# Staging of the next block's scale and shift columns in a small buffer for the output-projection stages

A Trainium2 kernel in raw Bass, reviewed for correctness before it was run.

## The reference

~~~python
import math, functools
import jax, jax.numpy as jnp
from jax import lax
import numpy as np
D_MODEL = 1024
BATCH = 1
SEQ = 128
DEPTH = 2
DEC_BATCH = 1
DEC_SEQ = 512
PAST_LEN = 256
GRID_W = 64
N_EVEN = (DEPTH + 1) // 2
N_ODD = DEPTH // 2
MIX_W = D_MODEL
HALF_W = MIX_W // 2
H_A = 4
DV_A = HALF_W // H_A
DK_A = DV_A // 2
GATE_RANK = 16
GLA_TAU = 16.0
GLA_CHUNK = 64
HD_B = 128
H_B = HALF_W // HD_B
KV_B = H_B // 2
HY_W = HALF_W
FILT_EMB = 33
FILT_BANDS = (FILT_EMB - 1) // 2
FILT_HID = 64
HY_MIN_DECAY = math.log(1e-2) / 1.5
HY_MAX_DECAY = math.log(1e-2) / 0.3
H_D = 4
V_D = HALF_W // H_D
NOPE_D = V_D
ROPE_D = NOPE_D // 2
Q_RANK = D_MODEL // 4
KV_RANK = D_MODEL // 8
FFN_H = -(-8 * D_MODEL // (3 * 256)) * 256
ROPE_THETA = 10000.0
Q_BLOCK = 128
EPS = 1e-6
EVEN_SIZES = [H_A * DK_A, H_A * DK_A, H_A * DV_A, H_A * DV_A, GATE_RANK, GATE_RANK, H_B * HD_B, KV_B * HD_B, KV_B * HD_B]
EVEN_SPLITS = [int(s) for s in np.cumsum(EVEN_SIZES)[:-1]]
IN_EVEN = sum(EVEN_SIZES)
ODD_SIZES = [3 * HY_W, Q_RANK, KV_RANK, ROPE_D]
ODD_SPLITS = [int(s) for s in np.cumsum(ODD_SIZES)[:-1]]
IN_ODD = sum(ODD_SIZES)
kernel_name = 'hybrid_diffusion_prefix_trunk_step'
def rms_norm(x, eps=EPS):
    xf = x.astype(jnp.float32)
    return (xf * lax.rsqrt(jnp.mean(xf * xf, axis=-1, keepdims=True) + eps)).astype(x.dtype)
def modulate(x, shift, scale):
    return rms_norm(x) * (1.0 + scale) + shift
def adaln(cvec, w_mod_l, b_mod_l):
    m = jax.nn.silu(cvec) @ w_mod_l + b_mod_l
    return jnp.split(m[:, None, :], 6, axis=-1)
def axial_rope_tables(n_tokens, dim):
    rows = n_tokens // GRID_W
    row = jnp.broadcast_to(jnp.arange(rows, dtype=jnp.float32)[:, None], (rows, GRID_W)).reshape(n_tokens)
    col = jnp.broadcast_to(jnp.arange(GRID_W, dtype=jnp.float32)[None, :], (rows, GRID_W)).reshape(n_tokens)
    n_freq = dim // 4
    inv = ROPE_THETA ** (-jnp.arange(n_freq, dtype=jnp.float32) / n_freq)
    ang = jnp.concatenate([row[:, None] * inv, col[:, None] * inv], axis=-1)
    return jnp.cos(ang), jnp.sin(ang)
def apply_rope(x, cos, sin):
    x1, x2 = jnp.split(x, 2, axis=-1)
    c = cos[None, :, None, :]
    s = sin[None, :, None, :]
    return jnp.concatenate([x1 * c - x2 * s, x1 * s + x2 * c], axis=-1).astype(x.dtype)
def block_attention(q, k, v, scale):
    B, Lq, H, dq = q.shape
    G = k.shape[2]
    rep = H // G
    dv = v.shape[-1]
    nb = Lq // Q_BLOCK
    qb = q.reshape(B, nb, Q_BLOCK, G, rep, dq).transpose(1, 0, 2, 3, 4, 5)
    def attend(qi):
        s = jnp.einsum('bqgrd,bkgd->bgrqk', qi, k, preferred_element_type=jnp.float32) * scale
        p = jax.nn.softmax(s, axis=-1).astype(v.dtype)
        return jnp.einsum('bgrqk,bkge->bqgre', p, v)
    o = lax.map(attend, qb)
    return o.transpose(1, 0, 2, 3, 4, 5).reshape(B, Lq, H, dv)
def gla_chunked(q, k, v, log_a, s0):
    B, L, H, dk = q.shape
    dv = v.shape[-1]
    n_chunks = L // GLA_CHUNK
    def chunks(t):
        return t.astype(jnp.float32).reshape(B, n_chunks, GLA_CHUNK, H, t.shape[-1]).transpose(1, 0, 3, 2, 4)
    xs = (chunks(q * dk ** -0.5), chunks(k), chunks(v), chunks(log_a))
    causal = jnp.tril(jnp.ones((GLA_CHUNK, GLA_CHUNK), dtype=bool))[:, :, None]
    def step(state, inp):
        qc, kc, vc, ac = inp
        b = jnp.cumsum(ac, axis=2)
        diff = b[:, :, :, None, :] - b[:, :, None, :, :]
        decay = jnp.exp(jnp.where(causal, diff, -jnp.inf))
        scores = jnp.einsum('bhid,bhjd,bhijd->bhij', qc, kc, decay)
        o = jnp.einsum('bhij,bhje->bhie', scores, vc) + jnp.einsum('bhid,bhde->bhie', qc * jnp.exp(b), state)
        b_last = b[:, :, -1:, :]
        new_state = state * jnp.exp(b_last[:, :, 0, :])[..., None] + jnp.einsum('bhjd,bhje->bhde', kc * jnp.exp(b_last - b), vc)
        return new_state, o
    s_fin, o = lax.scan(step, s0.astype(jnp.float32), xs)
    return o.transpose(1, 0, 3, 2, 4).reshape(B, L, H, dv), s_fin
def short_conv3(x, w, b):
    xp = jnp.pad(x, ((0, 0), (1, 1), (0, 0)))
    return xp[:, :-2] * w[0] + xp[:, 1:-1] * w[1] + xp[:, 2:] * w[2] + b
def implicit_filters(n_tokens, wf1, bf1, freq, wf2, bf2, wf3):
    t = jnp.linspace(0.0, 1.0, n_tokens, dtype=jnp.float32)[:, None]
    w = 2.0 * math.pi * jnp.arange(n_tokens, dtype=jnp.float32)[:, None] / n_tokens
    f = jnp.linspace(1e-4, FILT_BANDS - 1, FILT_BANDS, dtype=jnp.float32)[None, :]
    z = jnp.concatenate([t, jnp.cos(f * w), -jnp.sin(f * w)], axis=-1).astype(wf1.dtype)
    hid = jnp.sin(freq * (z @ wf1 + bf1))
    hid = jnp.sin(freq * (hid @ wf2 + bf2))
    filt = (hid @ wf3).astype(jnp.float32)
    deltas = jnp.abs(jnp.linspace(HY_MIN_DECAY, HY_MAX_DECAY, HY_W, dtype=jnp.float32))
    decay = jnp.exp(-t * deltas)
    return filt * jnp.concatenate([decay, decay], axis=-1)
def long_conv_bidir(u, filt):
    L = u.shape[1]
    n = 2 * L
    h_f, h_b = jnp.split(filt, 2, axis=-1)
    g = jnp.concatenate([h_f, jnp.zeros((1, HY_W), jnp.float32), jnp.flip(h_b[1:], axis=0)], axis=0)
    G = jnp.fft.rfft(g, axis=0)
    U = jnp.fft.rfft(u.astype(jnp.float32), n=n, axis=1)
    y = jnp.fft.irfft(U * G[None], n=n, axis=1)[:, :L]
    return y.astype(u.dtype)
def swiglu(h, w_in, w_out):
    g, u = jnp.split(h @ w_in, 2, axis=-1)
    return (jax.nn.silu(g) * u) @ w_out
def even_mixer(h, w_in, w_gf, b_gf, w_gb, b_gb, g_norm, g_q, g_k, w_out, ctx=None, rope=None):
    B, L, _ = h.shape
    q_a, k_a, v_a, r_a, z_f, z_b, q_g, k_g, v_g = jnp.split(h @ w_in, EVEN_SPLITS, axis=-1)
    q_a = q_a.reshape(B, L, H_A, DK_A)
    k_a = k_a.reshape(B, L, H_A, DK_A)
    v_a = v_a.reshape(B, L, H_A, DV_A)
    log_f = (jax.nn.log_sigmoid((z_f @ w_gf + b_gf).astype(jnp.float32)) / GLA_TAU).reshape(B, L, H_A, DK_A)
    log_b = (jax.nn.log_sigmoid((z_b @ w_gb + b_gb).astype(jnp.float32)) / GLA_TAU).reshape(B, L, H_A, DK_A)
    if ctx is None:
        s_f0 = jnp.zeros((B, H_A, DK_A, DV_A), jnp.float32)
        s_b0 = jnp.zeros((B, H_A, DK_A, DV_A), jnp.float32)
    else:
        s_f0, s_b0 = ctx[0], ctx[1]
    o_fw, s_f = gla_chunked(q_a, k_a, v_a, log_f, s_f0)
    o_bw, s_b = gla_chunked(jnp.flip(q_a, 1), jnp.flip(k_a, 1), jnp.flip(v_a, 1), jnp.flip(log_b, 1), s_b0)
    o_bw = jnp.flip(o_bw, 1)
    o_a = (rms_norm(o_fw + o_bw) * g_norm).astype(h.dtype) * jax.nn.silu(r_a).reshape(B, L, H_A, DV_A)
    o_a = o_a.reshape(B, L, HALF_W)
    q_g = rms_norm(q_g.reshape(B, L, H_B, HD_B)) * g_q
    k_g = rms_norm(k_g.reshape(B, L, KV_B, HD_B)) * g_k
    v_g = v_g.reshape(B, L, KV_B, HD_B)
    if ctx is None:
        keys, vals = k_g, v_g
        new_state = (s_f, s_b, k_g, v_g)
    else:
        cos, sin = rope
        q_g = apply_rope(q_g, cos, sin)
        keys = jnp.concatenate([ctx[2].astype(h.dtype), apply_rope(k_g, cos, sin)], axis=1)
        vals = jnp.concatenate([ctx[3].astype(h.dtype), v_g], axis=1)
        new_state = None
    o_g = block_attention(q_g, keys, vals, HD_B ** -0.5).reshape(B, L, HALF_W)
    return jnp.concatenate([o_a, o_g], axis=-1) @ w_out, new_state
def odd_mixer(h, w_in, w_conv, b_conv, skip, wf1, bf1, freq, wf2, bf2, wf3, g_q, w_qb, g_kv, w_kvb, w_out, ctx=None, rope=None):
    B, L, _ = h.shape
    u_hy, cq, ckv, kpe = jnp.split(h @ w_in, ODD_SPLITS, axis=-1)
    x0, x1, v = jnp.split(short_conv3(u_hy, w_conv, b_conv), 3, axis=-1)
    filt = implicit_filters(L, wf1, bf1, freq, wf2, bf2, wf3)
    gv = x1 * v
    y_hy = x0 * (long_conv_bidir(gv, filt) + gv * skip)
    q = ((rms_norm(cq) * g_q) @ w_qb).reshape(B, L, H_D, NOPE_D + ROPE_D)
    q_nope, q_pe = jnp.split(q, [NOPE_D], axis=-1)
    ckv = rms_norm(ckv) * g_kv
    if ctx is None:
        ckv_all, kpe_all = ckv, kpe
        new_state = (ckv, kpe)
    else:
        cos, sin = rope
        q_pe = apply_rope(q_pe, cos, sin)
        kpe_lat = apply_rope(kpe[:, :, None, :], cos, sin)[:, :, 0, :]
        ckv_all = jnp.concatenate([ctx[0].astype(h.dtype), ckv], axis=1)
        kpe_all = jnp.concatenate([ctx[1].astype(h.dtype), kpe_lat], axis=1)
        new_state = None
    Lk = ckv_all.shape[1]
    kv = (ckv_all @ w_kvb).reshape(B, Lk, H_D, NOPE_D + V_D)
    k_nope, vals = jnp.split(kv, [NOPE_D], axis=-1)
    keys = jnp.concatenate([k_nope, jnp.broadcast_to(kpe_all[:, :, None, :], (B, Lk, H_D, ROPE_D))], axis=-1)
    qf = jnp.concatenate([q_nope, q_pe], axis=-1)
    o_d = block_attention(qf, keys, vals, (NOPE_D + ROPE_D) ** -0.5).reshape(B, L, HALF_W)
    return jnp.concatenate([y_hy, o_d], axis=-1) @ w_out, new_state
def setup_inputs(seed: int = 0) -> dict:
    key = jax.random.key(seed)
    ks = iter(jax.random.split(key, 64))
    def nrm(shape, scale):
        return jax.random.normal(next(ks), shape, jnp.float32) * scale
    def gain(shape):
        return 1.0 + nrm(shape, 0.05)
    d = D_MODEL
    return {
        'x_prompt': nrm((BATCH, SEQ, d), 1.0),
        'x_sample': nrm((DEC_BATCH, DEC_SEQ, d), 1.0),
        'state_gla_fwd': nrm((DEC_BATCH, N_EVEN, H_A, DK_A, DV_A), 0.5),
        'state_gla_bwd': nrm((DEC_BATCH, N_EVEN, H_A, DK_A, DV_A), 0.5),
        'cache_gqa_k': nrm((DEC_BATCH, N_EVEN, PAST_LEN, KV_B, HD_B), 1.0),
        'cache_gqa_v': nrm((DEC_BATCH, N_EVEN, PAST_LEN, KV_B, HD_B), 1.0),
        'cache_mla_ckv': nrm((DEC_BATCH, N_ODD, PAST_LEN, KV_RANK), 1.0),
        'cache_mla_kpe': nrm((DEC_BATCH, N_ODD, PAST_LEN, ROPE_D), 1.0),
        'c': nrm((DEC_BATCH, d), 1.0),
        'c_ctx': nrm((d,), 1.0),
        'w_mod': nrm((DEPTH, d, 6 * d), 0.5 * d ** -0.5),
        'b_mod': nrm((DEPTH, 6 * d), 0.02),
        'w_in_even': nrm((N_EVEN, d, IN_EVEN), d ** -0.5),
        'w_gla_gate_f': nrm((N_EVEN, GATE_RANK, H_A * DK_A), GATE_RANK ** -0.5),
        'b_gla_gate_f': nrm((N_EVEN, H_A * DK_A), 0.1),
        'w_gla_gate_b': nrm((N_EVEN, GATE_RANK, H_A * DK_A), GATE_RANK ** -0.5),
        'b_gla_gate_b': nrm((N_EVEN, H_A * DK_A), 0.1),
        'g_gla_norm': gain((N_EVEN, DV_A)),
        'g_gqa_q': gain((N_EVEN, HD_B)),
        'g_gqa_k': gain((N_EVEN, HD_B)),
        'w_out_even': nrm((N_EVEN, MIX_W, d), MIX_W ** -0.5),
        'w_in_odd': nrm((N_ODD, d, IN_ODD), d ** -0.5),
        'w_hy_conv': nrm((N_ODD, 3, 3 * HY_W), 3 ** -0.5),
        'b_hy_conv': nrm((N_ODD, 3 * HY_W), 0.02),
        'hy_skip': nrm((N_ODD, HY_W), 0.5),
        'w_filt1': nrm((N_ODD, FILT_EMB, FILT_HID), FILT_EMB ** -0.5),
        'b_filt1': nrm((N_ODD, FILT_HID), 0.02),
        'filt_freq': gain((N_ODD, FILT_HID)),
        'w_filt2': nrm((N_ODD, FILT_HID, FILT_HID), FILT_HID ** -0.5),
        'b_filt2': nrm((N_ODD, FILT_HID), 0.02),
        'w_filt3': nrm((N_ODD, FILT_HID, 2 * HY_W), 0.1 * FILT_HID ** -0.5),
        'g_mla_q': gain((N_ODD, Q_RANK)),
        'w_mla_qb': nrm((N_ODD, Q_RANK, H_D * (NOPE_D + ROPE_D)), Q_RANK ** -0.5),
        'g_mla_kv': gain((N_ODD, KV_RANK)),
        'w_mla_kvb': nrm((N_ODD, KV_RANK, H_D * (NOPE_D + V_D)), KV_RANK ** -0.5),
        'w_out_odd': nrm((N_ODD, MIX_W, d), MIX_W ** -0.5),
        'w_ffn_in': nrm((DEPTH, d, 2 * FFN_H), d ** -0.5),
        'w_ffn_out': nrm((DEPTH, FFN_H, d), FFN_H ** -0.5),
        'g_final': gain((d,)),
    }
def reference(x_prompt, x_sample, state_gla_fwd, state_gla_bwd, cache_gqa_k, cache_gqa_v, cache_mla_ckv, cache_mla_kpe,
              c, c_ctx, w_mod, b_mod, w_in_even, w_gla_gate_f, b_gla_gate_f, w_gla_gate_b, b_gla_gate_b, g_gla_norm,
              g_gqa_q, g_gqa_k, w_out_even, w_in_odd, w_hy_conv, b_hy_conv, hy_skip, w_filt1, b_filt1, filt_freq,
              w_filt2, b_filt2, w_filt3, g_mla_q, w_mla_qb, g_mla_kv, w_mla_kvb, w_out_odd, w_ffn_in, w_ffn_out, g_final):
    L_s = x_sample.shape[1]
    rope_b = axial_rope_tables(L_s, HD_B)
    rope_d = axial_rope_tables(L_s, ROPE_D)
    c_pre = c_ctx[None, :]
    xc, xs = x_prompt, x_sample
    st_gf, st_gb, st_k, st_v, st_ckv, st_kpe = [], [], [], [], [], []
    for i in range(DEPTH):
        mc = adaln(c_pre, w_mod[i], b_mod[i])
        ms = adaln(c, w_mod[i], b_mod[i])
        hc = modulate(xc, mc[0], mc[1])
        hs = modulate(xs, ms[0], ms[1])
        if i % 2 == 0:
            j = i // 2
            mixer = functools.partial(even_mixer, w_in=w_in_even[j], w_gf=w_gla_gate_f[j], b_gf=b_gla_gate_f[j],
                                      w_gb=w_gla_gate_b[j], b_gb=b_gla_gate_b[j], g_norm=g_gla_norm[j],
                                      g_q=g_gqa_q[j], g_k=g_gqa_k[j], w_out=w_out_even[j])
            oc, st = mixer(hc)
            os_, _ = mixer(hs, ctx=(state_gla_fwd[:, j], state_gla_bwd[:, j], cache_gqa_k[:, j], cache_gqa_v[:, j]), rope=rope_b)
            st_gf.append(st[0])
            st_gb.append(st[1])
            st_k.append(st[2])
            st_v.append(st[3])
        else:
            j = i // 2
            mixer = functools.partial(odd_mixer, w_in=w_in_odd[j], w_conv=w_hy_conv[j], b_conv=b_hy_conv[j],
                                      skip=hy_skip[j], wf1=w_filt1[j], bf1=b_filt1[j], freq=filt_freq[j],
                                      wf2=w_filt2[j], bf2=b_filt2[j], wf3=w_filt3[j], g_q=g_mla_q[j],
                                      w_qb=w_mla_qb[j], g_kv=g_mla_kv[j], w_kvb=w_mla_kvb[j], w_out=w_out_odd[j])
            oc, st = mixer(hc)
            os_, _ = mixer(hs, ctx=(cache_mla_ckv[:, j], cache_mla_kpe[:, j]), rope=rope_d)
            st_ckv.append(st[0])
            st_kpe.append(st[1])
        xc = xc + mc[2] * oc
        xs = xs + ms[2] * os_
        xc = xc + mc[5] * swiglu(modulate(xc, mc[3], mc[4]), w_ffn_in[i], w_ffn_out[i])
        xs = xs + ms[5] * swiglu(modulate(xs, ms[3], ms[4]), w_ffn_in[i], w_ffn_out[i])
    y_prompt = rms_norm(xc) * g_final
    y_sample = rms_norm(xs) * g_final
    new_state_gla_fwd = jnp.stack(st_gf, axis=1)
    new_state_gla_bwd = jnp.stack(st_gb, axis=1)
    new_cache_gqa_k = jnp.stack(st_k, axis=1)
    new_cache_gqa_v = jnp.stack(st_v, axis=1)
    new_cache_mla_ckv = jnp.stack(st_ckv, axis=1)
    new_cache_mla_kpe = jnp.stack(st_kpe, axis=1)
    return (y_prompt, y_sample, new_state_gla_fwd, new_state_gla_bwd, new_cache_gqa_k, new_cache_gqa_v, new_cache_mla_ckv, new_cache_mla_kpe)
_drawn_inputs = setup_inputs
def setup_inputs(seed=0):
    import zlib
    import numpy as np
    out = dict(_drawn_inputs(seed))
    spreads = {}
    factors = {'state_gla_fwd': 8.0,
     'state_gla_bwd': 8.0,
     'cache_gqa_k': 8.0,
     'cache_gqa_v': 6.712,
     'cache_mla_ckv': 8.0,
     'cache_mla_kpe': 8.0,
     'g_gla_norm': 8.0,
     'g_gqa_q': 8.0,
     'b_hy_conv': 8.0,
     'b_filt1': 8.0,
     'filt_freq': 8.0,
     'b_filt2': 8.0,
     'g_mla_q': 8.0}
    for name, (base, spread) in spreads.items():
        noise = np.random.default_rng([zlib.crc32(name.encode()), seed]).standard_normal(out[name].shape)
        drawn = base * np.exp(spread * noise) if base else spread * noise
        out[name] = __import__('jax').numpy.asarray(drawn.astype(out[name].dtype))
    for name, factor in factors.items():
        out[name] = (out[name] * factor).astype(out[name].dtype)
    return out
~~~

## The kernel before

This version passed the check below.

Parts that the change does not touch are left out, as marked.

~~~python
from contextlib import ExitStack
import math
import numpy as np
import concourse.bass as bass
from concourse import mybir
F32 = mybir.dt.float32
F32R = mybir.dt.float32r
I8 = mybir.dt.int8
ACT = mybir.ActivationFunctionType
ALU = mybir.AluOpType
AX = mybir.AxisListType
P = 128
D = 1024
KD = D // P
LS, LP = 512, 128
T = LS + LP
TT = T // P
T1 = 384
T2 = T - T1
TS = T + 2
PAST = 256
NKEY = PAST + T
H_A, DK, DV = 4, 64, 128
HP = H_A // 2
H_B, KV_B, HD = 4, 2, 128
H_D, NOPE, ROPE, V_D = 4, 128, 64, 128
FFN = 2816
NF = FFN // P
GROUPS = (8, 8, 6)
HY = 512
EPS = 1e-6
TAU = 16.0
GRID_W = 64
FILT_EMB = 33
LEVELS = (64, 32, 16, 8, 4, 2, 1)
NPASS = len(LEVELS) + 1
PAIRS = ((0, 2), (2, 4), (4, 5))
IN_EVEN = 2592
IN_ODD = 1984
NMOD = 24
MOD_FIRST = 8
MOD_AT = 3
SHIFT, SCALE, GATE = 0, 8, 16
def host_constants():
# ... lines 45 to 53 left out
    def rope(dim, reps):
# ... lines 55 to 60 left out
        return np.tile(np.concatenate([cs, cs]), (reps, 1)), np.tile(np.concatenate([-sn, sn]), (reps, 1))
# ... lines 62 to 91 left out
VEC = {}
# ... lines 93 to 99 left out
NVEC = _row
U_EVEN = 0
N_EVEN_U = 11
def build_program(nc, i_, o_):
    ctx = ExitStack()
    with ctx:
        def sem(name):
            return ctx.enter_context(nc.semaphore(name))
# ... lines 108 to 112 left out
                at = place[0]
                place[0] = (at + size + 31) // 32 * 32
                assert place[0] <= nc.sbuf_usable_end, (name, place[0])
            sb_at[name] = at
            return nc.alloc_sbuf_tensor_at(name, shape, dt, offset=at)
        x = sb("x", [P, KD, T])
        hh_at = place[0]
        hin_a = [sb(f"in_a_{n}", [P, KD, TS], F32R) for n in ("high", "rest")]
        hlo_at = sb_at["in_a_rest"]
        ident = sb("ident", [P, P])
        ones = sb("ones", [P, P])
        vecs = sb("vecs", [P, NVEC])
        bmod = sb("bmod", [P, 96])
        mod = sb("mod", [P, 2, 48, 2])
        sc = sb("sc", [P, KD, 32])
        modrow = sb("modrow", [P, 256])
        rstd = sb("rstd", [P, 1, T])
        shifted = sb("shifted", [P, 2, 2, 2])
        epst = sb("epst", [P, 1])
        ssq = sb("ssq", [P, T])
        sq = sb("sq", [P, 2, T])
        tmp = sb("tmp", [P, 2, T])
        hbuf = sb("hbuf", [P, 4, T], at=sb_at["sq"])
        perm = sb("perm", [P, 2, P])
        work_at = place[0]
        raw = [sb(f"raw{s}", [P, 2048]) for s in range(2)]
        whi = [sb(f"whi{s}", [P, 2048], F32R) for s in range(2)]
        wlo = [sb(f"wlo{s}", [P, 2048], F32R) for s in range(2)]
        modw = [sb(f"modw{s}", [P, 2048]) for s in range(2)]
        phase_at = place[0]
        phase_end = nc.sbuf_usable_end
        def area(start, end):
            pos = [start]
            def take(name, shape, dt=F32):
                at = pos[0]
                t = sb(name, shape, dt, at=at)
                pos[0] = (at + int(np.prod(shape[1:])) * (1 if dt == I8 else 4) + 31) // 32 * 32
# ... lines 150 to 152 left out
        ta = area(phase_at, phase_end)
        hin_b = [ta(f"in_b_{n}", [P, KD, TS], F32R) for n in ("high", "rest")]
        b_end = sb_at["in_b_rest"] + KD * TS * 4
        tokens = lambda pair: [t[:, :, 2:TS] for t in pair]
        hhi, hlo = tokens(hin_a)
        hhi_b, hlo_b = tokens(hin_b)
        gact = ta("gact", [P, 2, T])
        hidf = ta("hidf", [P, 2, T])
# ... lines 161 to 181 left out
        spilled = nc.dram_tensor("filter_spectrum", [P, 12, HY], F32).ap()
# ... lines 183 to 230 left out
        UW = 644
        CW = UW - 3
# ... lines 233 to 263 left out
        ua = ctx.enter_context(nc.psum_tensor("ua", [P, 3, 512], F32))
        ub = ctx.enter_context(nc.psum_tensor("ub", [P, 3, 512], F32))
        pm = ctx.enter_context(nc.psum_tensor("pm", [P, 512], F32))
        pt = ctx.enter_context(nc.psum_tensor("pt", [P, 512], F32))
# ... lines 268 to 408 left out
        N_FFN_U = sum(GROUPS) + KD * len(GROUPS)
        U_ODD = U_FFN0 + N_FFN_U
        U_OUT1 = U_ODD + 8
        U_FFN1 = U_OUT1 + KD
        U_END = U_FFN1 + N_FFN_U
        JOBS = [(h, b) for h in range(4) for b in range(4)] + [(h, 4) for h in range(4)]
# ... lines 415 to 435 left out
        EVEN_COLS = [(1536, 128), (0, 256), (256, 256), (512, 256), (768, 256), (1024, 256), (1280, 256),
                     (1568, 256), (1824, 256), (2080, 256), (2336, 256)]
        ODD_COLS = [(0, 256), (256, 256), (512, 256), (768, 256), (1024, 256), (1280, 256), (1536, 256), (1792, 256)]
        Z_U, QA_U, KA_U, VA_U, RA_U, QG_U, KG_U, VG_U = 0, 1, 2, 3, 5, 7, 9, 10
        @block.sync
        def _(sp):
# ... lines 442 to 565 left out
            for a in range(2):
                sp.dma_start(cachep[:, :, a, :], i_["cache_mla_kpe"][0, 0].rearrange("(t p) c -> p t c", p=P)
                             ).then_inc(l_ldp, 16)
            sp.wait_ge(unit_done, U_OUT1)
            sp.dma_start(dft2[:, :, :], i_["c_dft"].rearrange("(t p) f -> p t f", p=P)).then_inc(h_ld, 16)
            sp.dma_start(dftp2[:, :], i_["c_dft_p"]).then_inc(h_ld, 16)
# ... lines 572 to 593 left out
        def _(pool):
# ... lines 595 to 604 left out
            for k in range(KD):
                if k >= 4:
                    pool.wait_ge(h_lo, k - 3)
                pool.tensor_tensor(hbuf[:, k % 4], x[:, k], rstd[:, 0], ALU.mult).then_inc(hx, 1)
            pool.wait_ge(unit_done, N_EVEN_U)
# ... lines 610 to 632 left out
            for d in range(2):
# ... lines 634 to 636 left out
                pool.tensor_tensor(dd[:, d].rearrange("p g (c t) -> p (g c) t", t=P), v,
                                   v[:, :, e:e + 1].to_broadcast([P, HP * TT, P]), ALU.subtract).then_inc(st_d, 1)
            pool.wait_ge(unit_done, U_ODD)
            for c in (0, LS + 1, UW - 2):
# ... lines 641 to 643 left out
        def _(pe):
# ... lines 645 to 682 left out
            for k in range(KD):
# ... lines 684 to 692 left out
                ins.then_inc(xt_t, 1)
            def mod_mm_at(n, half, s, first=False):
                pe.wait_ge(m_w[s], 16 * half + 16)
                if not first:
                    pe.wait_ge(m_row, n)
# ... lines 698 to 880 left out
            def attention(layer, q_of, k_of, v_of):
                J, R = 20 * layer, 8 * layer
# ... lines 883 to 987 left out
            for n in range(8):
                unit(U_ODD + n, (U_ODD + n) % 2, KD, 256, *hin_b, ready=(h_lo, 2 * KD) if n == 0 else None,
                     middle=(lambda: norm_sum(2)) if n == 0 else None, lead=2)
            pe.wait_ge(unit_free[0], (U_OUT1 + 1) // 2)
            pe.wait_ge(unit_free[1], U_OUT1 // 2)
            for t in range(TT):
                pe.wait_ge(gv_ok, 4)
# ... lines 995 to 1083 left out
        def _(act):
            n_step = [0]
            def after(ins):
                n_step[0] += 1
                ins.then_inc(act_step, 1)
# ... lines 1089 to 1101 left out
            def square(q, n):
                if KD * q + n >= 2:
                    act.wait_ge(ssq_added, KD * q + n - 1)
                act.activation(sq[:, n % 2], x[:, n], ACT.Square, scale=D ** -0.5).then_inc(sq_ready, 1)
            filter_sine(0)
            for k in range(KD):
# ... lines 1108 to 1115 left out
            for t in range(TT):
                if t >= 2:
                    act.wait_ge(f_fr, t - 1)
                act.activation(fdec[:, t % 2], delta[:, :], ACT.Exp, scale=negt[:, t:t + 1]).then_inc(f_dec, 1)
            def spectrum_out(n):
                act.wait_ge(g_mm, n + 1)
# ... lines 1122 to 1132 left out
            def norm():
                for k in range(KD):
                    act.wait_ge(hmod, k + 1)
                    act.activation(hhi[:, k], hbuf[:, k % 4], ACT.Copy).then_inc(h_hi, 1)
                    if k < 4:
                        spectrum_out(4 + 2 * k)
                        spectrum_out(5 + 2 * k)
            def w_high(u, s, width):
                act.wait_ge(w_raw[s], 16 * (u // 2) + 16)
                if u >= 2:
                    act.wait_ge(unit_done, u - 1)
                act.activation(whi[s][:, 0:width], raw[s][:, 0:width], ACT.Copy).then_inc(w_hi, 1)
            w_high(0, 0, KD * EVEN_COLS[0][1])
            norm()
            def copy_out(u, s, tiles, dst, func=ACT.Copy, scale=1.0):
                act.wait_ge(unit_done, u + 1)
                act.activation(dst[:, :, 0:T1], sets[s][:, 0:tiles, 0:T1], func, scale=scale)
                act.activation(dst[:, :, T1:T], sets[s][:, 2, 0:tiles * T2].rearrange("p (j t) -> p j t", j=tiles),
                               func, scale=scale).then_inc(unit_free[s], 1)
            for n, (c0, w) in enumerate(EVEN_COLS):
                if n + 1 < N_EVEN_U:
# ... lines 1154 to 1161 left out
                if n == Z_U:
                    act.wait_ge(unit_done, n + 1)
                    act.activation(zz[:, 0:T1], sets[s][0:32, 0, 0:T1], ACT.Copy)
                    act.activation(zz[:, T1:T], sets[s][0:32, 2, 0:T2], ACT.Copy).then_inc(unit_free[s], 1)
                elif n == QA_U:
                    act.wait_ge(g_out, 16)
# ... lines 1168 to 1170 left out
                elif n in (VA_U, VA_U + 1, VG_U):
                    act.wait_ge(unit_done, n + 1)
                    dst = vg[:, PAST // P:, :] if n == VG_U else va[:, :, (n - VA_U) * 256:(n - VA_U) * 256 + 256]
                    act.activation(dst, sets[s][:, :, :].rearrange("p b c -> p (b c)")[:, 0:TT * 256]
                                   .rearrange("p (t c) -> p t c", t=TT), ACT.Copy).then_inc(unit_free[s], 1)
                elif n in (RA_U, RA_U + 1):
                    copy_out(n, s, 2, ra[:, 2 * (n - RA_U):2 * (n - RA_U) + 2], ACT.Silu)
# ... lines 1178 to 1189 left out
            level_exp(1)
            act.activation(q2[:, :, :], qa[:, :, :], ACT.Copy, scale=2.0).then_inc(q2_ok, 1)
            for m, (c0, c1) in enumerate(PAIRS):
                act.wait_ge(sc_mm, m + 1)
# ... lines 1194 to 1203 left out
            for d in range(2):
# ... lines 1205 to 1207 left out
                act.activation(dd[:, d], dd[:, d], ACT.Exp, scale=-1.0 / TAU)
                act.activation(qs[:, d], cum[:, d], ACT.Exp, scale=1.0 / TAU).then_inc(st_e, 1)
            mf = mm_[:, :, :, :].rearrange("p a g t -> p (a g t)")
            df = dd[:, :, :, :].rearrange("p a g t -> p (a g t)")
            act.wait_ge(sc_cp, 3 * NPASS)
            for c in range(TT):
# ... lines 1214 to 1216 left out
                act.activation(mf[:, (c % 2) * 512:(c % 2) * 512 + 512], banks[c], ACT.Square,
                               scale=DV ** -0.5).then_inc(o_sq, 1)
                act.wait_ge(o_ss, c + 1)
                act.activation(df[:, c * 512:c * 512 + 512], banks[6 + c % 2], ACT.Ln, bias=epst[:, :]).then_inc(o_ln, 1)
            act.wait_ge(o_ln, TT)
            for c in range(TT):
                r_ = df[:, c * 512:c * 512 + 512]
                act.activation(r_, r_, ACT.Exp, scale=-0.5).then_inc(o_iv, 1)
            def head_norms(base, n_tiles, src):
                for n in range(n_tiles + 1):
                    if n < n_tiles:
                        if n >= 2:
                            act.wait_ge(n_ss, base + n - 1)
                        act.activation(nsq[:, n % 2], src(n), ACT.Square, scale=HD ** -0.5).then_inc(n_sq, 1)
                    if n >= 1:
                        m = n - 1
# ... lines 1233 to 1236 left out
                for m in range(n_tiles):
                    act.activation(nrs[:, m], nrs[:, m], ACT.Exp, scale=-0.5).then_inc(n_iv, 1)
            act.wait_ge(o_mm, TT)
            head_norms(0, 6, lambda n: qg[:, n] if n < H_B else kg[:, n - H_B, PAST:NKEY])
            act.wait_ge(kv_t, 1)
            act.activation(kout[:, :, :], pt[:, 0:2 * P].rearrange("p (g c) -> p g c", g=2), ACT.Copy).then_inc(kv_c, 1)
            def attention(layer, scale, dst_hi):
                J, R = 20 * layer, 8 * layer
                for n in range(len(JOBS) + 3):
                    if n < len(JOBS):
# ... lines 1247 to 1251 left out
                        act.activation(prob[:, n % 2, 0:width],
                                       sets[n % 2][:, 0:2, :].rearrange("p b c -> p (b c)")[:, 0:width], ACT.Exp,
                                       bias=anmax[:, n:n + 1], scale=scale, accum_out=asum[:, n:n + 1]).then_inc(at_e, 1)
                    m = n - 1
                    if 0 <= m < 16:
# ... lines 1257 to 1260 left out
                        act.activation(probt[:, 4:6, b * P:(b + 1) * P],
                                       ub[:, 2, 0:2 * P].rearrange("p (t c) -> p t c", t=2), ACT.Copy).then_inc(at_c2, 1)
                    m = n - 2
                    if 0 <= m < len(JOBS) and last_of_run(m):
                        h, b = JOBS[m]
                        r = run_of(m)
                        act.wait_ge(at_pv, R + r + 1)
                        tok = slice(0, LS) if b < 4 else slice(LS, T)
                        act.activation(dst_hi[:, 4 + h, tok], (pm, pt)[r % 2][:, 0:tok.stop - tok.start], ACT.Copy
                                       ).then_inc(at_hi, 1)
            attention(0, HD ** -0.5, hhi)
            def ring_high(u, hf, s, width, up=None):
                act.wait_ge(w_raw[s], 16 * hf + 16)
                if up is not None:
                    act.wait_ge(w_up[s], 16 * up)
                act.wait_ge(unit_done, u - 1)
                act.activation(whi[s][:, 0:width], raw[s][:, 0:width], ACT.Copy).then_inc(w_hi, 1)
            def after_next(u0, i, j, width, last, nxt, up=None):
                if last:
                    if nxt is None:
                        return
                    width, up = nxt
                ring_high(u0 + 2 * i + j + 2, (u0 + j) // 2 + i + 1, (u0 + j) % 2, width, up)
            def scaled_high(dst, layer, half, n):
                d = dst[:, bass.ds(n, 1), :].rearrange("p a t -> p (a t)")
                x_ = x[:, bass.ds(n, 1), :].rearrange("p a t -> p (a t)")
                for v, (a, b) in enumerate(((0, LS), (LS, T))):
                    act.activation(d[:, 2 + a:2 + b], x_[:, a:b], ACT.Copy,
                                   scale=mod[:, layer, bass.ds(24 * half + SCALE + n, 1), v])
                act.activation(d[:, 0:2], mod[:, layer, bass.ds(24 * half + SHIFT + n, 1), :]
                               .rearrange("p a v -> p (a v)"), ACT.Copy).then_inc(h_hi, 1)
            def out_stage(u0, width, nxt, q=None, h_out=None):
                def body(i, last):
                    for j in range(2):
                        after_next(u0, i, j, width, last, nxt)
                        if q is not None:
                            n = 2 * i + j
                            act.wait_ge(x_up, x_count[0] + n + 1)
                            if h_out:
                                scaled_high(*h_out, n)
                            act.wait_ge(ssq_added, KD * q + n - 1)
                            act.activation(sq[:, j], x[:, bass.ds(n, 1), :].rearrange("p a t -> p (a t)"),
                                           ACT.Square, scale=D ** -0.5).then_inc(sq_ready, 1)
                pairs(act, KD, body)
                x_count[0] += KD
            x_count = [0]
            def ffn_stage(layer, q, u0, nxt, hidden, h_out):
                t0 = 0
                for gn in GROUPS:
                    def body(i, last):
                        for j in range(2):
                            after_next(u0, i, j, 2048, last, (gn * P, None), (NF * layer + t0) // 2 + i + 2)
                            if t0 == 0 and isinstance(i, int) and i == 0 and j == 0:
                                norm_scale(q)
                            s = (u0 + j) % 2
                            act.wait_ge(g_pre, NF * layer + t0 + 2 * i + j + 1)
                            for v, (a, b) in enumerate(((0, LS), (LS, T))):
                                ins = act.activation(gact[:, j, a:b], gact[:, j, a:b], ACT.Silu,
                                                     bias=shifted[:, s, 0, v:v + 1])
                            ins.then_inc(g_act, 1)
                            act.wait_ge(hid_f, NF * layer + t0 + 2 * i + j + 1)
                            act.activation(hidden[:, bass.ds(2 * i + j, 1), :].rearrange("p a t -> p (a t)"), hidf[:, j],
                                           ACT.Copy).then_inc(hid_hi, 1)
                    pairs(act, gn, body, peel_first=t0 == 0)
                    u0 += gn
                    end = t0 + gn == NF
                    out_stage(u0, gn * P, nxt if end else (2048, (NF * layer + t0 + gn) // 2 + 1), q + 1 if end else None,
                              h_out if end else None)
                    u0 += KD
                    t0 += gn
            for u in (U_OUT0, U_OUT0 + 1):
                ring_high(u, u // 2, u % 2, 1024)
            out_stage(U_OUT0, 1024, (2048, 1), 1, (hin_b[0], 0, 1))
            ffn_stage(0, 1, U_FFN0, (2048, None), hhi, (hin_b[0], 1, 0))
            def middle_taps(g, units):
                act.wait_ge(u_shift, units)
                if g:
                    act.wait_ge(c_ok, 4 * g)
                for n in range(4 * g, 4 * g + 4):
                    m = (n + 4) % 12
                    w = vecs[:, VEC["w_hy_conv"] + 12 + m:VEC["w_hy_conv"] + 13 + m]
                    b = vecs[:, VEC["b_hy_conv"] + m:VEC["b_hy_conv"] + m + 1]
                    act.activation((x1c, gv, x0c)[g][:, m % 4, 0:CW], uh[:, m, 1:1 + CW], ACT.Identity, bias=b,
                                   scale=w).then_inc(c_mid, 1)
            for n in range(8):
                u = U_ODD + n
                s = u % 2
                if n + 2 < 8:
                    if n + 2 == 7:
                        act.wait_ge(w_kpe, 16)
                    w_high(u + 2, s, 2048)
                if n == 0:
# ... lines 1353 to 1355 left out
                for j in range(2):
                    for v, (a, b) in enumerate(((0, LS), (LS, T))):
                        if n < 6:
                            t = uh[:, 2 * n + j, 1 + a + v:1 + b + v]
# ... lines 1360 to 1367 left out
            for t in range(TT):
                act.wait_ge(gv_t, t + 1)
                act.wait_ge(c_ok, 12)
                act.activation(gvt[:, t], banks[t], ACT.Copy).then_inc(gv_c, 1)
            for n in range(10):
                act.wait_ge(u_mm, n + 1)
                dst = spec[:, n] if n < 8 else specp[:, n - 8]
                act.activation(dst, banks[n % 8], ACT.Copy).then_inc(u_ev, 1)
            for n in range(8):
                c, b = n // 2, n % 2
                act.wait_ge(y_f, n + 1)
                tok = slice(0, LS) if b == 0 else slice(LS, T)
                act.activation(hhi_b[:, c, tok], tmp[:, n % 2, 0:tok.stop - tok.start], ACT.Copy).then_inc(y_hi, 1)
            act.wait_ge(y_lo, 8)
            for m in range(2):
                act.activation(sq[:, m], cq[:, m], ACT.Square, scale=(2 * P) ** -0.5).then_inc(l_sq, 1)
            act.wait_ge(l_ss, 1)
            act.activation(sq[:, 0], ckv[:, PAST:NKEY], ACT.Square, scale=P ** -0.5).then_inc(l_sq, 1)
            for n in range(2):
                act.wait_ge(l_ss, n + 1)
                inv_sqrt(tmp[:, n], ((slice(0, T1), sets[n][:, 0, 0:T1]),
                                     (slice(T1, T), sets[n][:, 1, 0:T2]))).then_inc(l_rs, 1)
            act.wait_ge(l_ot, 1)
            act.activation(ckout[:, :], pm[:, 0:P + ROPE], ACT.Copy).then_inc(l_oc, 1)
            for n in range(17):
                act.wait_ge(l_mm, n + 1)
                s = sets[n % 2]
                if n < 6:
                    dst = qn[:, n] if n < 4 else qp[:, n - 4]
                    act.activation(dst[:, 0:T1], s[:, 0, 0:T1], ACT.Copy)
                    ins = act.activation(dst[:, T1:T], s[:, 1, 0:T2], ACT.Copy)
                elif n < 10:
                    ins = act.activation(kn[:, n - 6], s[:, 0:2, :].rearrange("p b c -> p (b c)")[:, 0:NKEY], ACT.Copy)
                else:
                    ins = act.activation(vm[:, n - 10], s[:, 0, :], ACT.Copy)
                ins.then_inc(l_ev, 1)
            attention(1, (NOPE + ROPE) ** -0.5, hhi_b)
            for u in (U_OUT1, U_OUT1 + 1):
                ring_high(u, u // 2, u % 2, 1024)
            out_stage(U_OUT1, 1024, (2048, NF // 2 + 1), 3, (hin_a[0], 1, 1))
            ffn_stage(1, 3, U_FFN1, None, hhi_b, None)
            act.wait_ge(ssq_sum, 5)
            inv_sqrt(rstd[:, 0], ((slice(0, T1), pm[:, 0:T1]), (slice(T1, T), pt[:, 0:T2]))).then_inc(rs_ready, 1)
            for k in range(KD):
                act.wait_ge(fin_t, k + 1)
                s = sets[k % 2]
                col = slice(k * P, (k + 1) * P)
                act.activation(yout[:, 0:3, col], s[:, 0, 0:T1].rearrange("p (t c) -> p t c", t=3), ACT.Copy)
                act.activation(yout[:, 3:5, col], s[:, 1, 0:T2].rearrange("p (t c) -> p t c", t=2), ACT.Copy
                               ).then_inc(fin_c, 1)
        @block.vector
        def _(dve):
            n_step = [0]
            def after(ins):
                n_step[0] += 1
                ins.then_inc(dve_step, 1)
                dve.wait_ge(dve_step, n_step[0])
            dve.wait_ge(vec_t, 1)
# ... lines 1426 to 1434 left out
            TWO_PI = (6.28125, 0.00193500518798828125, 2 * math.pi - 6.28125 - 0.00193500518798828125)
            ROUND = 12582912.0
            def filter_argument(n):
# ... lines 1438 to 1442 left out
                dve.tensor_scalar(farg[:, 0:LS], pm[0:64, 0:LS], b, fr, ALU.add, ALU.mult)
                after(dve.tensor_scalar(farg[:, LS:T], pt[0:64, 0:LP], b, fr, ALU.add, ALU.mult))
                after(dve.tensor_scalar(fk[:, :], farg[:, :], 1.0 / (2 * math.pi), ROUND, ALU.mult, ALU.add))
                after(dve.tensor_scalar(fk[:, :], fk[:, :], ROUND, None, ALU.subtract))
                for part in TWO_PI:
                    after(dve.scalar_tensor_tensor(farg[:, :], fk[:, :], -part, farg[:, :], ALU.mult, ALU.add))
                dve.tensor_scalar(farg[:, :], farg[:, :], 3.1415925, -3.1415925, ALU.min, ALU.max).then_inc(f_arg, 1)
            filter_argument(0)
# ... lines 1451 to 1510 left out
            def h_rest(k):
                dve.wait_ge(h_hi, k + 1)
                dve.tensor_tensor(hlo[:, k], hbuf[:, k % 4], hhi[:, k].bitcast(F32), ALU.subtract).then_inc(h_lo, 1)
            def w_rest(u, s, width):
                dve.wait_ge(w_hi, u + 1)
                dve.tensor_tensor(wlo[s][:, 0:width], raw[s][:, 0:width], whi[s][:, 0:width].bitcast(F32),
                                  ALU.subtract).then_inc(w_lo, 1)
            w_rest(0, 0, KD * EVEN_COLS[0][1])
            norm()
# ... lines 1520 to 1624 left out
            for c in range(TT):
# ... lines 1626 to 1635 left out
                dve.tensor_tensor(hlo[:, 0:4, tok], heads(w_), hhi[:, 0:4, tok].bitcast(F32),
                                  ALU.subtract).then_inc(o_fr, 1)
            dve.wait_ge(qk_t, 1)
            dve.tensor_copy(kg[:, :, 0:PAST], ub[:, 2, :].rearrange("p (g t) -> p g t", g=KV_B)).then_inc(qk_c, 1)
# ... lines 1640 to 1648 left out
            def rotate(base, n, t, cs, sn, swapped):
# ... lines 1650 to 1652 left out
                dve.tensor_tensor(rot[:, n % 2, :], swapped, sn, ALU.mult)
                after(dve.tensor_tensor(t, t, cs, ALU.mult))
                dve.tensor_tensor(t, t, rot[:, n % 2, :], ALU.add).then_inc(r_ok, 1)
            dve.wait_ge(kv_c, 1)
# ... lines 1657 to 1659 left out
            def attention(layer, scale, dst):
                J, R = 20 * layer, 8 * layer
                def maximum(n):
                    width = PAST + LS if JOBS[n][1] < 4 else LP
                    dve.wait_ge(at_s, J + n + 1)
                    after(dve.tensor_reduce(amax[:, n:n + 1],
                                            sets[n % 2][:, 0:2, :].rearrange("p b c -> p (b c)")[:, 0:width],
                                            AX.X, ALU.max))
                    dve.tensor_scalar(anmax[:, n:n + 1], amax[:, n:n + 1], -scale, None, ALU.mult).then_inc(at_nm, 1)
                maximum(0)
                for n in range(len(JOBS) + 3):
                    if n < len(JOBS):
                        width = PAST + LS if JOBS[n][1] < 4 else LP
                        dve.wait_ge(at_e, J + n + 1)
                        after(dve.reciprocal(ainv[:, n:n + 1], asum[:, n:n + 1]))
                        dve.tensor_scalar(prob[:, n % 2, 0:width], prob[:, n % 2, 0:width], ainv[:, n:n + 1], None,
                                          ALU.mult).then_inc(at_p, 1)
# ... lines 1677 to 1691 left out
                    m = n - 2
                    if 0 <= m < len(JOBS) and last_of_run(m):
                        h, b = JOBS[m]
                        r = run_of(m)
                        dve.wait_ge(at_hi, R + r + 1)
                        tok = slice(0, LS) if b < 4 else slice(LS, T)
                        dve.tensor_tensor(dst[1][:, 4 + h, tok], (pm, pt)[r % 2][:, 0:tok.stop - tok.start],
                                          dst[0][:, 4 + h, tok].bitcast(F32), ALU.subtract).then_inc(at_lo, 1)
            attention(0, HD ** -0.5, (hhi, hlo))
            def after_next(u0, i, j, width, last, nxt):
                if last:
                    if nxt is None:
                        return
                    width = nxt
                w_rest(u0 + 2 * i + j + 2, (u0 + j) % 2, width)
            x_count = [0]
            def one(t):
                return t.rearrange("p a t -> p (a t)")
            def scaled_rest(dst, layer, half, n, q):
                dve.wait_ge(h_hi, KD * q + n + 1)
                hi, lo = (one(t[:, bass.ds(n, 1), :]) for t in dst)
                x_ = one(x[:, bass.ds(n, 1), :])
                for v, (a, b) in enumerate(((0, LS), (LS, T))):
                    dve.scalar_tensor_tensor(lo[:, 2 + a:2 + b], x_[:, a:b],
                                             mod[:, layer, bass.ds(24 * half + SCALE + n, 1), v],
                                             hi[:, 2 + a:2 + b].bitcast(F32), ALU.mult, ALU.subtract)
                dve.tensor_tensor(lo[:, 0:2], one(mod[:, layer, bass.ds(24 * half + SHIFT + n, 1), :]),
                                  hi[:, 0:2].bitcast(F32), ALU.subtract).then_inc(h_lo, 1)
            def out_stage(layer, half, u0, width, nxt, q=None, h_out=None, with_mod=False):
                if q is not None:
                    dve.wait_ge(ssq_sum, q)
                    after(dve.memset(ssq[:, :], 0.0))
                if x_count[0]:
                    dve.wait_ge(x_up, x_count[0])
                def add(n, j):
                    dve.wait_ge(sq_ready, KD * q + n + 1)
                    dve.wait_ge(ssq_added, KD * q + n)
                    dve.tensor_tensor(ssq[:, :], ssq[:, :], sq[:, j], ALU.add).then_inc(ssq_added, 1)
                def body(i, last):
                    for j in range(2):
                        n, s = 2 * i + j, (u0 + j) % 2
                        if with_mod and last and j == 0:
                            mod_reduce(1, NMOD, 0)
                            mod_row(NMOD + 1)
                        dve.wait_ge(unit_done, u0 + 2 * i + j + 1)
                        for a, b, v, src in ((0, T1, 0, sets[s][:, 0, 0:T1]), (T1, LS, 0, sets[s][:, 2, 0:LS - T1]),
                                             (LS, T, 1, sets[s][:, 2, LS - T1:T2])):
                            gate = mod[:, layer, bass.ds(24 * half + GATE + n, 1), v]
                            xs = one(x[:, bass.ds(n, 1), a:b])
                            ins = dve.scalar_tensor_tensor(xs, src, gate, xs, ALU.mult, ALU.add)
                        ins.then_inc(unit_free[s], 1)
                        dve.wait_ge(unit_free[s], (u0 + j) // 2 + i + 1)
                        dve.sem_inc(x_up, 1)
                        after_next(u0, i, j, width, last, nxt)
                        if h_out:
                            scaled_rest(*h_out, n, q)
                        if q is not None:
                            add(n, j)
                        if with_mod and isinstance(i, int) and i == 0 and j == 1:
                            mod_row(NMOD)
                pairs(dve, KD, body, peel_first=with_mod)
                x_count[0] += KD
            def ffn_stage(layer, q, u0, nxt, with_mod, hidden, h_out):
                t0 = 0
                for gn in GROUPS:
                    def body(i, last):
                        for j in range(2):
                            u, s = u0 + 2 * i + j, (u0 + j) % 2
                            dve.wait_ge(unit_done, u + 1)
                            dve.wait_ge(rs_ready, q + 1)
                            dve.tensor_copy(shifted[:, s], sets[s][:, 0:2, 0:2])
                            dve.tensor_tensor(gact[:, j, 0:T1], sets[s][:, 0, 2:2 + T1], rstd[:, 0, 0:T1], ALU.mult)
                            dve.tensor_tensor(gact[:, j, T1:T], sets[s][:, 2, 0:T2], rstd[:, 0, T1:T],
                                              ALU.mult).then_inc(g_pre, 1)
# ... lines 1766 to 1773 left out
                            dve.wait_ge(unit_free[s], (u0 + j) // 2 + i + 1)
                            dve.wait_ge(g_act, NF * layer + t0 + 2 * i + j + 1)
                            for v, (a, b) in enumerate(((0, LS), (LS, T))):
                                ins = dve.scalar_tensor_tensor(hidf[:, j, a:b], hidf[:, j, a:b], shifted[:, s, 1, v:v + 1],
                                                               gact[:, j, a:b], ALU.add, ALU.mult)
                            ins.then_inc(hid_f, 1)
                            dve.wait_ge(hid_hi, NF * layer + t0 + 2 * i + j + 1)
                            h_ = bass.ds(2 * i + j, 1)
                            dve.tensor_tensor(one(hidden[1][:, h_, :]), hidf[:, j], one(hidden[0][:, h_, :].bitcast(F32)),
                                              ALU.subtract).then_inc(hid_lo, 1)
                    pairs(dve, gn, body)
                    if with_mod and t0 + gn == NF:
                        mod_reduce(1, 2 * NMOD - 1, NMOD - 1)
                        mod_finish(1, 0, NMOD)
                    u0 += gn
                    end = t0 + gn == NF
                    out_stage(layer, 1, u0, gn * P, nxt if end else 2048, q + 1 if end else None, h_out if end else None)
                    u0 += KD
                    t0 += gn
            for u in (U_OUT0, U_OUT0 + 1):
                w_rest(u, u % 2, 1024)
            out_stage(0, 0, U_OUT0, 1024, 2048, 1, (hin_b, 0, 1), with_mod=True)
            ffn_stage(0, 1, U_FFN0, 2048, True, (hhi, hlo), (hin_b, 1, 0))
            def outer_taps(g):
                for n in range(4 * g, 4 * g + 4):
# ... lines 1799 to 1801 left out
                    dve.wait_ge(c_mid, n + 1)
                    after(dve.scalar_tensor_tensor(dst, uh[:, m, 0:CW], w(0), dst, ALU.mult, ALU.add))
                    dve.scalar_tensor_tensor(dst, uh[:, m, 2:2 + CW], w(2), dst, ALU.mult, ALU.add).then_inc(c_ok, 1)
                    if g == 1:
# ... lines 1806 to 1856 left out
            for n in range(8):
# ... lines 1858 to 1866 left out
                dve.wait_ge(y_hi, n + 1)
                dve.tensor_tensor(hlo_b[:, c, tok], t_, hhi_b[:, c, tok].bitcast(F32), ALU.subtract).then_inc(y_lo, 1)
            dve.wait_ge(l_t, 1)
            dve.tensor_copy(ckv[:, 0:PAST], pm[:, 0:PAST])
# ... lines 1871 to 1910 left out
_INS = ['x_prompt', 'x_sample', 'state_gla_fwd', 'state_gla_bwd', 'cache_gqa_k', 'cache_gqa_v', 'cache_mla_ckv',
# ... lines 1912 to 1915 left out
_OUTS = [(1, LP, D), (1, LS, D), (1, 1, H_A, DK, DV), (1, 1, H_A, DK, DV), (1, 1, LP, KV_B, HD),
         (1, 1, LP, KV_B, HD), (1, 1, LP, 128), (1, 1, LP, ROPE)]
def lay_out(nc, inputs):
    arrays, ins, outs = {}, {}, []
    for name, a in [(n, np.ascontiguousarray(inputs[n])) for n in _INS] + list(host_constants().items()):
        arrays[f"in_{name}"] = a
        ins[name] = nc.dram_tensor(f"in_{name}", a.shape, mybir.dt.from_np(a.dtype), kind="ExternalInput").ap()
    for n, shape in enumerate(_OUTS):
        outs.append(nc.dram_tensor(f"out_{n}", shape, F32, kind="ExternalOutput").ap())
# ... lines 1925 to 1934 left out
~~~

## The change

The output stages write the next block's matmul input as a high part on the Scalar engine and a rest on the Vector engine, and both parts need that block's modulation scale and shift. The change has the Vector engine copy the two columns for tile `n` out of `mod` into a small double-buffered tile, `nextmod`, while it would otherwise wait for the matmul unit. Both engines then read the scale and shift at fixed addresses instead of through register-held offsets into `mod`. The high part's count is now raised on the last wide activation, with the two shift columns written first.

~~~diff
--- before.py
+++ after.py
@@ -127,8 +127,9 @@
         sc = sb("sc", [P, KD, 32])
         modrow = sb("modrow", [P, 256])
         rstd = sb("rstd", [P, 1, T])
         shifted = sb("shifted", [P, 2, 2, 2])
+        nextmod = sb("nextmod", [P, 2, 2, 2])
         epst = sb("epst", [P, 1])
         ssq = sb("ssq", [P, T])
         sq = sb("sq", [P, 2, T])
         tmp = sb("tmp", [P, 2, T])
@@ -1280,25 +1281,24 @@
                     if nxt is None:
                         return
                     width, up = nxt
                 ring_high(u0 + 2 * i + j + 2, (u0 + j) // 2 + i + 1, (u0 + j) % 2, width, up)
-            def scaled_high(dst, layer, half, n):
+            def scaled_high(dst, n, j):
                 d = dst[:, bass.ds(n, 1), :].rearrange("p a t -> p (a t)")
                 x_ = x[:, bass.ds(n, 1), :].rearrange("p a t -> p (a t)")
+                act.activation(d[:, 0:2], nextmod[:, j, 1], ACT.Copy)
                 for v, (a, b) in enumerate(((0, LS), (LS, T))):
-                    act.activation(d[:, 2 + a:2 + b], x_[:, a:b], ACT.Copy,
-                                   scale=mod[:, layer, bass.ds(24 * half + SCALE + n, 1), v])
-                act.activation(d[:, 0:2], mod[:, layer, bass.ds(24 * half + SHIFT + n, 1), :]
-                               .rearrange("p a v -> p (a v)"), ACT.Copy).then_inc(h_hi, 1)
+                    ins = act.activation(d[:, 2 + a:2 + b], x_[:, a:b], ACT.Copy, scale=nextmod[:, j, 0, v:v + 1])
+                ins.then_inc(h_hi, 1)
             def out_stage(u0, width, nxt, q=None, h_out=None):
                 def body(i, last):
                     for j in range(2):
                         after_next(u0, i, j, width, last, nxt)
                         if q is not None:
                             n = 2 * i + j
                             act.wait_ge(x_up, x_count[0] + n + 1)
                             if h_out:
-                                scaled_high(*h_out, n)
+                                scaled_high(h_out, n, j)
                             act.wait_ge(ssq_added, KD * q + n - 1)
                             act.activation(sq[:, j], x[:, bass.ds(n, 1), :].rearrange("p a t -> p (a t)"),
                                            ACT.Square, scale=D ** -0.5).then_inc(sq_ready, 1)
                 pairs(act, KD, body)
@@ -1329,10 +1329,10 @@
                     u0 += KD
                     t0 += gn
             for u in (U_OUT0, U_OUT0 + 1):
                 ring_high(u, u // 2, u % 2, 1024)
-            out_stage(U_OUT0, 1024, (2048, 1), 1, (hin_b[0], 0, 1))
-            ffn_stage(0, 1, U_FFN0, (2048, None), hhi, (hin_b[0], 1, 0))
+            out_stage(U_OUT0, 1024, (2048, 1), 1, hin_b[0])
+            ffn_stage(0, 1, U_FFN0, (2048, None), hhi, hin_b[0])
             def middle_taps(g, units):
                 act.wait_ge(u_shift, units)
                 if g:
                     act.wait_ge(c_ok, 4 * g)
@@ -1403,9 +1403,9 @@
                 ins.then_inc(l_ev, 1)
             attention(1, (NOPE + ROPE) ** -0.5, hhi_b)
             for u in (U_OUT1, U_OUT1 + 1):
                 ring_high(u, u // 2, u % 2, 1024)
-            out_stage(U_OUT1, 1024, (2048, NF // 2 + 1), 3, (hin_a[0], 1, 1))
+            out_stage(U_OUT1, 1024, (2048, NF // 2 + 1), 3, hin_a[0])
             ffn_stage(1, 3, U_FFN1, None, hhi_b, None)
             act.wait_ge(ssq_sum, 5)
             inv_sqrt(rstd[:, 0], ((slice(0, T1), pm[:, 0:T1]), (slice(T1, T), pt[:, 0:T2]))).then_inc(rs_ready, 1)
             for k in range(KD):
@@ -1706,18 +1706,20 @@
                 w_rest(u0 + 2 * i + j + 2, (u0 + j) % 2, width)
             x_count = [0]
             def one(t):
                 return t.rearrange("p a t -> p (a t)")
-            def scaled_rest(dst, layer, half, n, q):
+            def next_mod(layer, half, n, j):
+                for e, at in enumerate((SCALE, SHIFT)):
+                    ins = dve.tensor_copy(nextmod[:, j, e], one(mod[:, layer, bass.ds(24 * half + at + n, 1), :]))
+                after(ins)
+            def scaled_rest(dst, n, j, q):
                 dve.wait_ge(h_hi, KD * q + n + 1)
                 hi, lo = (one(t[:, bass.ds(n, 1), :]) for t in dst)
                 x_ = one(x[:, bass.ds(n, 1), :])
                 for v, (a, b) in enumerate(((0, LS), (LS, T))):
-                    dve.scalar_tensor_tensor(lo[:, 2 + a:2 + b], x_[:, a:b],
-                                             mod[:, layer, bass.ds(24 * half + SCALE + n, 1), v],
+                    dve.scalar_tensor_tensor(lo[:, 2 + a:2 + b], x_[:, a:b], nextmod[:, j, 0, v:v + 1],
                                              hi[:, 2 + a:2 + b].bitcast(F32), ALU.mult, ALU.subtract)
-                dve.tensor_tensor(lo[:, 0:2], one(mod[:, layer, bass.ds(24 * half + SHIFT + n, 1), :]),
-                                  hi[:, 0:2].bitcast(F32), ALU.subtract).then_inc(h_lo, 1)
+                dve.tensor_tensor(lo[:, 0:2], nextmod[:, j, 1], hi[:, 0:2].bitcast(F32), ALU.subtract).then_inc(h_lo, 1)
             def out_stage(layer, half, u0, width, nxt, q=None, h_out=None, with_mod=False):
                 if q is not None:
                     dve.wait_ge(ssq_sum, q)
                     after(dve.memset(ssq[:, :], 0.0))
@@ -1732,8 +1734,10 @@
                         n, s = 2 * i + j, (u0 + j) % 2
                         if with_mod and last and j == 0:
                             mod_reduce(1, NMOD, 0)
                             mod_row(NMOD + 1)
+                        if h_out:
+                            next_mod(*h_out[1:], n, j)
                         dve.wait_ge(unit_done, u0 + 2 * i + j + 1)
                         for a, b, v, src in ((0, T1, 0, sets[s][:, 0, 0:T1]), (T1, LS, 0, sets[s][:, 2, 0:LS - T1]),
                                              (LS, T, 1, sets[s][:, 2, LS - T1:T2])):
                             gate = mod[:, layer, bass.ds(24 * half + GATE + n, 1), v]
@@ -1743,9 +1747,9 @@
                         dve.wait_ge(unit_free[s], (u0 + j) // 2 + i + 1)
                         dve.sem_inc(x_up, 1)
                         after_next(u0, i, j, width, last, nxt)
                         if h_out:
-                            scaled_rest(*h_out, n, q)
+                            scaled_rest(h_out[0], n, j, q)
                         if q is not None:
                             add(n, j)
                         if with_mod and isinstance(i, int) and i == 0 and j == 1:
                             mod_row(NMOD)
~~~

## The check

The check is the build for the chip, then a run in the instruction-level simulator with its race detector on. The run must end, and the outputs must be finite and agree with the reference within bounds. The ways it can end:

A. it passes
B. a data race: two accesses to the same memory (SBUF, PSUM or DRAM) that nothing orders, a PSUM bank conflict among them
C. a semaphore race: a wait that different increments can meet, or an increment or clear that is not ordered with a wait and can change what the wait sees
D. deadlock or hang: instructions wait on each other for ever, whether the build finds the cycle, the simulator stops, or the run times out
E. NaN or inf turns up in an output or on the way
F. wrong values: finite, but they differ from the reference by more than the check allows
G. a read of memory that was never written or still holds another tile's data, or an access out of bounds
H. the build refuses the kernel: no space, an operand or instruction that the hardware rules do not allow, or a check of the builder such as low-precision accumulation
I. the chip stops the program with an error

## The review, before the run

**`nextmod`, Vector write to Scalar read.** `next_mod` writes slot `j` before the three gate updates. The last update carries `ins.then_inc(unit_free[s], 1)`. The Vector engine waits for that count and only then runs `dve.sem_inc(x_up, 1)`. The Scalar engine reads after `act.wait_ge(x_up, x_count[0] + n + 1)`. The queue completes in order, as the three `x` updates already assumed, so the copies have landed. Safe.

**`nextmod`, reuse.** Slot `j` is rewritten at tile `n+2`. By then the Vector engine has passed `dve.wait_ge(h_hi, KD * q + n + 1)`, and `h_hi` is now raised by the last of the three Scalar reads. Its own reads in `scaled_rest` precede `add(n, j)`, whose completion is awaited at tile `n+1` through `ssq_added`. Safe.

**`h_hi`, `h_lo`, `x_up`.** There is still one increment per tile, so no consumer's number moves.

**Shapes and space.** `one(mod[:, layer, ds, :])` is `[P, 2]`, as is `nextmod[:, j, e]`. The scale operand is `[P, 1]`. The tile costs 32 bytes per partition and sits before `epst`, so `hbuf`, laid over `sq` and `tmp`, keeps its layout. The phase areas move up by 32 bytes. Their exact slack is not shown.

**Numerics.** The same values pass through an fp32 copy. Nothing changes.

**`dve_step`, the place that deserves the least trust.** `next_mod` ends in `after(ins)`. That helper does `n_step[0] += 1`, `ins.then_inc(dve_step, 1)` and `dve.wait_ge(dve_step, n_step[0])`. The count is a Python integer, advanced when the code is traced.

`next_mod` is called inside `body`, which `pairs` drives. `isinstance(i, int) and i == 0`, `bass.ds(n, 1)` and `peel_first` show that the middle trips are a runtime loop traced once, with `i` in a register. The other self-waits in this body count with `i` or `n`: `(u0 + j) // 2 + i + 1` and `KD * q + n`. The visible `after` call in this stage is outside the loop, and `mod_reduce` and `mod_row` are confined to peeled trips.

`KD = 8` gives four trips of two tiles.
- Stage `U_OUT0` peels the first and last trips. Two looped trips raise `dve_step` by 4, while `n_step` grows by 2. The surplus is 2.
- The last output stage of the layer-0 FFN peels only the last trip. Three looped trips give 6 increments against 2 counted. The total surplus is 6.
- Stage `U_OUT1` adds 4 more, making 10.

The repeated waits inside the loop are already met, which does no harm because the `unit_free` self-wait orders the copy. The damage comes afterwards. Every later `after` asks for a number below the one its own instruction brings the semaphore to, so it no longer waits for its own instruction.

Places that rely on it:
- `outer_taps`: `after(dve.scalar_tensor_tensor(dst, uh[:, m, 0:CW], w(0), dst, ...))`, followed at once by an instruction that reads `dst`.
- `attention(1, ...)`: `amax` into `anmax`, and `ainv` into the scaling of `prob`.
- The first `next_mod` after `mod_finish(1, 0, NMOD)`. The `after` on the `ssq` memset used to stand between the two. It is now stale, so whether the write of `mod` is still ordered before this read would have to be checked.
- Any `after` within `mod_reduce` in the peeled last trip of `U_OUT0`, which would be the earliest.

The Trainium skill's "VectorE: DVE Perf Modes" page says that back-to-back Vector instructions do not make a read-after-write safe without a semaphore. The kernel's many self-waits follow that rule. Reads that no remaining wait covers become unordered accesses on one engine.

The early waits cannot hang. Only the Vector engine raises `dve_step` in the shown code, in order, so no wait has rival increments. If the simulator runs the engine in order, the values may still be right, but the race detector should object.

A 2%, B 88%, C 4%, D 1%, E 1%, F 1%, G 1%, H 2%, I 0%

Forecast: B

## The result

The version failed with a data race.

~~~text
RaceCondition: Single-core race (core 0)
READ(mod_56) without proper synchronization with prior op WRITE(mod_56) which is DVE instruction #807, but this READ is only synchronized with DVE instructions through #806.
Prior Instruction I-13822 : DVE TensorTensor wait:S[mod_reduced]>=48 out=[dt.float32@mod_56_set+96:[[192, 128], [2, 48]]] in=[dt.float32@mod_56_set+96:[[192, 128], [2, 48]], dt.float32@bmod_55_set+48:[[96, 128], [1, 48]]] op=AluOpType.add 
Current Instruction I-13825 : DVE TensorScalarPtr wait:S[dve_step]>=97 out=[dt.float32@mod_56_set+112:[[192, 128], [1, 16]]] in=[dt.float32@mod_56_set+112:[[192, 128], [1, 16]], 1] op0=AluOpType.add reverse0=False op1=AluOpType.bypass reverse1=False apply_transpose=False is_tensor_scalar_addr=False is_scalar_tensor_tensor=False is_tensor_tensor_scan=False negate_second_output=False  update:S[dve_step]++1
~~~

## The repair

A later version passed the same check. Against the failing version:

~~~diff
--- before.py
+++ after.py
@@ -1703,20 +1703,19 @@
                     if nxt is None:
                         return
                     width = nxt
                 w_rest(u0 + 2 * i + j + 2, (u0 + j) % 2, width)
             x_count = [0]
             def one(t):
                 return t.rearrange("p a t -> p (a t)")
             def next_mod(layer, half, n, j):
                 for e, at in enumerate((SCALE, SHIFT)):
-                    ins = dve.tensor_copy(nextmod[:, j, e], one(mod[:, layer, bass.ds(24 * half + at + n, 1), :]))
-                after(ins)
+                    dve.tensor_copy(nextmod[:, j, e], one(mod[:, layer, bass.ds(24 * half + at + n, 1), :]))
             def scaled_rest(dst, n, j, q):
                 dve.wait_ge(h_hi, KD * q + n + 1)
                 hi, lo = (one(t[:, bass.ds(n, 1), :]) for t in dst)
                 x_ = one(x[:, bass.ds(n, 1), :])
                 for v, (a, b) in enumerate(((0, LS), (LS, T))):
                     dve.scalar_tensor_tensor(lo[:, 2 + a:2 + b], x_[:, a:b], nextmod[:, j, 0, v:v + 1],
                                              hi[:, 2 + a:2 + b].bitcast(F32), ALU.mult, ALU.subtract)
                 dve.tensor_tensor(lo[:, 0:2], nextmod[:, j, 1], hi[:, 0:2].bitcast(F32), ALU.subtract).then_inc(h_lo, 1)
             def out_stage(layer, half, u0, width, nxt, q=None, h_out=None, with_mod=False):
~~~

## Why

**The fault.** `next_mod` ends in `after(ins)`. That helper keeps its target in a Python list: `n_step[0] += 1`, `ins.then_inc(dve_step, 1)`, `dve.wait_ge(dve_step, n_step[0])`. The target grows once per traced call, while the semaphore grows once per executed instruction. The two agree only where each call runs exactly once.

`next_mod` is called in `body` of the Vector engine's `out_stage`, which `pairs(dve, KD, body, peel_first=with_mod)` drives. The definition of `pairs` is left out. However, `bass.ds(n, 1)` and `isinstance(i, int) and i == 0` show that the middle trips are a runtime loop traced once.

**The arithmetic.** `KD = 8` gives four trips of two tiles. In the `U_OUT0` stage, `with_mod=True` peels the first trip, and the last is peeled for `last`. Two looped trips raise `dve_step` by 4 while `n_step` grows by 2, so the semaphore runs 2 ahead.

The next stages in code order are the layer-0 FFN. Its first two output stages get `h_out` None and do not call `next_mod`. Before its last output stage comes `mod_finish(1, 0, NMOD)`, so the surplus there is still 2.

**The message.** `mod` is `[P, 2, 48, 2]`, a row of 192 elements, so offset 96 is the start of layer 1. Instruction I-13822 adds `bmod` into elements 96, 98, ..., 190, which is one variant of all 48 columns. It waits for `S[mod_reduced]>=48`, and 48 is `2 * NMOD`. I-13825 reads and writes elements 112 to 127, which are layer 1 columns 8 to 15, with `op0=AluOpType.add` and the constant 1. The two share the eight even elements 112 to 126. This fits `mod_finish(1, 0, NMOD)`, whose body is left out.

I-13825 waits for `S[dve_step]>=97`. With a surplus of 2, the 97th increment came two increments before the one meant, so the wait is already met. The detector therefore counts the read as ordered only through #806, while the write is #807. The message does not show which wait reaches #806; I-13822's own wait on `mod_reduced` is a possible source.

**The repair.** Removing `after(ins)` is the whole cure. `dve_step` is again raised once for each step of `n_step`, as far as the printed lines show, so the wait in `mod_finish` means its own instruction again. Dropping the name `ins` merely goes with that.

The copy does not need the removed wait:
- The later gate update raises `unit_free[s]`, and the Vector engine waits with `dve.wait_ge(unit_free[s], (u0 + j) // 2 + i + 1)`. That target carries the trip in `i`.
- Only then come `dve.sem_inc(x_up, 1)`, which releases the Scalar engine's reads, and the Vector engine's own reads in `scaled_rest`.

The repaired version passed with this ordering, so it is a cure and not a silenced check. The rest of the failing change stands in the repaired version: `nextmod`, the moved `h_hi` increment and the new operands of `scaled_high` and `scaled_rest`. None of it was at fault.

**Not settled.** The run stopped at the first race. Whether the stale waits in the last FFN output stage, `outer_taps` or `attention(1, ...)` would also have been reported, and whether any value came out wrong, was not run. The surplus of 2 is counted from code, since the message does not print the semaphore's value.

## On a chip

Harm on a chip is likely but was not run: the Trainium skill's "VectorE: DVE Perf Modes" page reports stale reads between consecutive Vector instructions with no semaphore, including a `[P,1]` result used as the next instruction's scalar operand. By the count above, `attention(1, ...)` runs with a surplus of 6, so the stale wait would leave `ainv` and the scaling of `prob` in a pattern close to that one. The reported pair itself may survive, because the instruction numbers leave room for another Vector instruction between the two, and the page says one intervening op removed the staleness it measured.

## The review in hindsight

The review was right in cause and letter. The deciding step was to set the Python counter against the runtime loop: "The count is a Python integer, advanced when the code is traced", then "Two looped trips raise `dve_step` by 4, while `n_step` grows by 2." It also saw that the surplus harms later waits and not the new copy, which `unit_free` orders. The repair, which deletes the increment together with its wait, bears that out.

Its list of victims did not include the pair reported. It looked for a stale read of `mod` at the first `next_mod` after `mod_finish`, while the detector stopped inside what fits `mod_finish` itself. Its conditional candidate for the earliest site, an `after` in `mod_reduce`, was not what the tool reported. The bodies of both helpers are left out, so this is no fault in the reading.

## What to carry to other kernels

When a self-wait helper counts in Python, check every new call for a runtime loop around it: a traced call counts once, but its increment executes on every trip. The surplus stays in the semaphore, so look for the damage at the same wait on later trips and at later waits on it, which can pass before their own instruction has finished. Inside such a loop, look for a wait whose target is computed from the loop index, on a semaphore that the Python count does not use, and check that it covers the instruction and comes before every reader of its result, as the `unit_free[s]` wait did here.
